# A change to a kernel

A Trainium2 kernel in raw Bass. Each change is traced through the code before it is run; then its result is given, and at the end why.

## The inputs

From the reference program:

~~~python
D_MODEL = 1024
BATCH = 1
SEQ = 512
DEPTH = 4
N_MIXERS = 3
EPS = 1e-6
N_GLA = (DEPTH + 2) // 3
N_SGU = (DEPTH + 1) // 3
N_FOX = DEPTH // 3
GLA_HEADS = 4
GLA_DK = D_MODEL // (2 * GLA_HEADS)
GLA_DV = D_MODEL // GLA_HEADS
GLA_KD = GLA_HEADS * GLA_DK
GLA_VD = GLA_HEADS * GLA_DV
GLA_RANK = 16
GLA_NORMALIZER = 16.0
GLA_CHUNK = 64
GLA_IN = 2 * GLA_KD + 2 * GLA_VD + GLA_RANK
SGU_WIDTH = D_MODEL
SGU_GROUPS = 4
SGU_GDIM = SGU_WIDTH // SGU_GROUPS
SGU_CHUNK = 128
SGU_IN = 3 * SGU_WIDTH
FOX_HEADS = 16
FOX_DH = 64
FOX_AD = FOX_HEADS * FOX_DH
FOX_BLOCK = 128
FOX_IN = 4 * FOX_AD + FOX_HEADS
FORGET_BIAS_INIT = 2.0
DEPTH_2 = 2
N_MIXERS_2 = 2
NEG_INF = -1e30
MIX_WIDTH = D_MODEL
TOK_WIDTH = 3 * MIX_WIDTH // 4
MEM_WIDTH = MIX_WIDTH // 4
DILATED_GROUPS = ((128, 1), (512, 4), (2048, 16))
ATT_HEAD_DIM = 64
ATT_HEADS = TOK_WIDTH // ATT_HEAD_DIM
HEADS_PER_GROUP = ATT_HEADS // len(DILATED_GROUPS)
BAND_BLOCK = 64
REL_BUCKETS = 32
REL_MAX_DIST = 1024
def setup_inputs(seed=0):
    out = dict(first_inputs(seed))
    for name, value in second_inputs(seed + 1).items():
        if name != "x":
            out[name + "_2"] = value
    return out
def setup_inputs(seed=0):
    import zlib
    import numpy as np
    out = dict(_drawn_inputs(seed))
    spreads = {}
    factors = {'fox_b_f': 75.176, 'dn_out_norm_2': 19.72, 'fox_g_q': 3.718, 'fox_g_k': 3.915}
    for name, (base, spread) in spreads.items():
        noise = np.random.default_rng([zlib.crc32(name.encode()), seed]).standard_normal(out[name].shape)
        drawn = base * np.exp(spread * noise) if base else spread * noise
        out[name] = jnp.asarray(drawn.astype(out[name].dtype))
    for name, factor in factors.items():
        out[name] = (out[name] * factor).astype(out[name].dtype)
    return out
~~~

## The kernel

This version passes the check below. Parts that the changes do not touch are left out, as marked.

~~~python
import itertools
from contextlib import ExitStack
import concourse.bass as bass
from concourse import mybir
F32 = mybir.dt.float32
F32R = mybir.dt.float32r
I8 = mybir.dt.int8
BF16 = mybir.dt.bfloat16
ALU = mybir.AluOpType
ACT = mybir.ActivationFunctionType
AX = mybir.AxisListType.X
P = 128
S = 512
TT = S // P
# ... lines 15 to 22 left out
GH, GDK, GDV = 4, 128, 256
# ... lines 24 to 26 left out
FH, FD = 16, 64
AH, AHG = 12, 4
DILS = (1, 4, 16)
HALF = 64
NBUCKET, MAXDIST = 32, 1024
MH, MD, ML = 4, 64, 256
NH = 6
# ... lines 34 to 41 left out
def program(nc, io, out):
    ctx = ExitStack()
    with ctx:
# ... lines 45 to 50 left out
        PS = ctx.enter_context(nc.psum_tensor("PS", [P, 8, 512], F32))
# ... lines 52 to 63 left out
        ident = sb("ident", [P, P])
        ones = sb("ones", [P, P])
        vrows = sb("vrows", [P, P])
        vcols = sb("vcols", [P, P])
        eps = sb("eps", [P, 1])
# ... lines 69 to 87 left out
        def then_dve(ins):
            own["dve"] += 1
            ins.then_inc(dve_own, 1)
            nc.vector.wait_ge(dve_own, own["dve"])
# ... lines 92 to 271 left out
        def pool_setup():
# ... lines 273 to 276 left out
            pool.memset(ones[:], 1.0).then_inc(consts, 1)
# ... lines 278 to 297 left out
        def pe_setup():
# ... lines 299 to 301 left out
            nc.tensor.transpose(PS[:, 7, 0:NVEC], vrows[0:NVEC, :], ident[0:NVEC, 0:NVEC]).then_inc(vecT_done, 1)
# ... lines 303 to 308 left out
        def dve_setup():
            nc.vector.memset(eps[:], EPS).then_inc(vcols_done, 1)
# ... lines 311 to 319 left out
        def act_bands():
            nc.scalar.wait_ge(vecT_done, 2)
            nc.scalar.activation(band.rows[:], PS[0:AHG, 4:7, :], ACT.Copy).then_inc(band_rows, 1)
            nc.scalar.wait_ge(band_rows, 1)
            nc.scalar.dma_start(scr_rows.rearrange("(g h) n -> h g n", h=AHG), band.rows[:]).then_inc(band_flat, 16)
# ... lines 325 to 347 left out
        start = region("start", xn=([P, TT, D],), mod=([P, 4, 4 * BW],), pad=([P, 2, BW],), tabs=([NBUCKET + 1, 3, 512],),
                       rows=([AHG, 3, 512],), table=([NBUCKET + 1, AH],))
# ... lines 350 to 382 left out
        def dve_mod_first():
# ... lines 384 to 386 left out
            for k in range(M0):
                if k % 2 == 0:
                    v.wait_ge(m0_landed[k // 2], 16)
                v.scalar_tensor_tensor(out=macc[:, 0:4 * BW], in0=first_mod[k // 2][:, k % 2, :], scalar=cond[:, k:k + 1],
                                       in1=macc[:, 0:4 * BW], op0=ALU.mult, op1=ALU.add).then_inc(m0_used, 1)
# ... lines 392 to 404 left out
        def dve_mod(s, lo, hi):
            for i in range(lo, min(hi, KT * len(mod_columns(s)))):
# ... lines 407 to 412 left out
                nc.vector.scalar_tensor_tensor(out=acc, in0=mraw[:, n % MS, 0, :], scalar=cond[:, i % KT:i % KT + 1], in1=acc,
                                               op0=ALU.mult, op1=ALU.add).then_inc(m_used, 1)
# ... lines 415 to 429 left out
        def dve_modfin(s, banks):
            v = PS[:, banks[0], 0:4 * KT].rearrange("p (j e) -> p j e", e=2)[:, :, 0]
            nc.vector.wait_ge(mfin, s + 1)
            if s < DEPTH:
                nc.vector.tensor_copy(modc[:, s % 2, 1, :], v[:, 0:KT])
                nc.vector.scalar_tensor_tensor(out=modc[:, s % 2, 0, :], in0=v[:, KT:2 * KT], scalar=1.0,
                                               in1=vcol("pre", KT * s), op0=ALU.add, op1=ALU.mult).then_inc(modc_done, 1)
# ... lines 437 to 450 left out
        def pre_act_rows(q, xw, src, nt):
            for t in range(nt):
# ... lines 453 to 455 left out
                nc.scalar.activation(q.st[:, 8 + t:9 + t], q.st[:, t:t + 1], ACT.Sqrt, bias=eps[:]).then_inc(q.pre.sd, 1)
        def pre_act_cols(q, scale, nt, place):
            for k in range(KT):
                if k == 0:
                    nc.scalar.wait_ge(q.pre.tr, q.tb + nt)
                if k >= 2:
                    nc.scalar.wait_ge(q.pre.split, q.kb + k - 1)
                nc.scalar.activation(hf[:, k % 2, 0:nt * P], place(k), ACT.Identity, scale=scale[:, k:k + 1],
                                     bias=0.0).then_inc(q.pre.hf, 1)
# ... lines 465 to 589 left out
        def trans_act(cur, nxt, L):
            a = nc.scalar
            n0 = TT * L
            def squares(t):
# ... lines 594 to 600 left out
                a.activation(stat[:, 28 + t:29 + t], stat[:, 16 + t:17 + t], ACT.Sqrt, bias=eps[:]).then_inc(trans.sd, 1)
            def xsquares(t):
# ... lines 603 to 609 left out
                a.activation(stat[:, 8 + t:9 + t], stat[:, t:t + 1], ACT.Sqrt, bias=eps[:]).then_inc(trans.sdx, 1)
            def spread(t):
# ... lines 612 to 616 left out
                for k in range(KT):
                    ins = a.activation(tmp[:, k * P:(k + 1) * P], PS[:, 2 * t + k // 4, (k % 4) * P:(k % 4 + 1) * P],
                                       ACT.Identity, scale=nxt.scale[:, k:k + 1],
                                       bias=nxt.bias[:, k:k + 1] if nxt.bias is not None else 0.0)
# ... lines 621 to 655 left out
        def trans_dve(cur, nxt, L):
            v = nc.vector
            n0 = TT * L
            def post(t):
# ... lines 660 to 670 left out
                v.tensor_tensor(x[:, t, :], x[:, t, :], y, ALU.add).then_inc(x_done, 1)
# ... lines 672 to 712 left out
        def gla_layer(i, j):
# ... lines 714 to 762 left out
            def pe():
                pe_ = nc.tensor
                def part(b, forms, c):
# ... lines 766 to 864 left out
            def act():
# ... lines 866 to 871 left out
                a.activation(r.qT[:], PS[:, 4:8, :], ACT.Copy, scale=float(GDK) ** -0.5).then_inc(ps_evac, 1)
# ... lines 873 to 880 left out
                a.activation(z_, z_, ACT.Ln, bias=1.0).then_inc(q.lab, 1)
# ... lines 882 to 894 left out
                def squares(g):
                    a.wait_ge(q.o, g + 1)
                    for t in range(TT):
                        then_act(a.activation(ajunk[:, 0:GDV], PS[:, 5 + t // 2, (t % 2) * GDV:(t % 2 + 1) * GDV], ACT.Square,
                                              scale=float(GDV) ** -0.5, accum_out=stat[:, 40 + t:41 + t]))
                    a.activation(stat[:, 44:48], stat[:, 40:44], ACT.Sqrt, bias=eps[:]).then_inc(q.rstd, 1)
                for h, g in heads:
                    for l in range(NE):
                        c = NE * g + l
                        a.wait_ge(q.e, c + 1)
                        a.activation(r.E[:, c % 2, :], r.E[:, c % 2, :], ACT.Exp, scale=1 / 16).then_inc(q.ex, 1)
# ... lines 906 to 918 left out
                        if l == 2:
# ... lines 920 to 923 left out
                            a.activation(r.dec[:], b_(h).rearrange("p (t s) -> p t s", t=TT)[:, :, P - 1], ACT.Exp,
                                         scale=1 / 16).then_inc(q.dec, 1)
                            a.activation(r.QX[:], b_(h), ACT.Exp, scale=1 / 16).then_inc(q.dec, 1)
# ... lines 927 to 935 left out
            def pool():
                p = nc.gpsimd
                pool_mod(i + 1, 28)
                for h, g in heads:
                    p.wait_ge(q.b_done, g + 1)
                    bt = b_(h).rearrange("p (t s) -> p t s", t=TT)
                    for l in range(NE):
# ... lines 943 to 951 left out
                        if l == 0:
                            p.tensor_tensor(e.rearrange("p (t s) -> p t s", t=TT),
                                            bt[:, :, P - 1:P].to_broadcast([P, TT, P]), bt, ALU.subtract).then_inc(q.e, 1)
# ... lines 955 to 966 left out
            def dve():
# ... lines 968 to 1009 left out
                for h, g in heads:
                    def copy_level(l):
                        c = NE * g + l
                        v.wait_ge(*((q.pe_e, c + 1) if l else (q.dg, g + 1)))
                        mask = ident[:].bitcast(mybir.dt.int32) if l == 0 else lvl[:, l - 1, :]
# ... lines 1015 to 1070 left out
        def sgu_layer(i, j):
# ... lines 1072 to 1100 left out
            def pe():
# ... lines 1102 to 1107 left out
                def part(b, c0, c1):
# ... lines 1109 to 1129 left out
                t_.matmul(PS[:, 5, :], ones[:], r.wsT[:].rearrange("p g t -> p (g t)"), start=True, stop=True).then_inc(q.wsT, 1)
                part(Z0, 2, 4)
                t_.wait_ge(q.vn, TT)
# ... lines 1133 to 1136 left out
                t_.wait_ge(q.gated, 4)
# ... lines 1138 to 1140 left out
                t_.wait_ge(q.gated, KT)
            def act():
                a = nc.scalar
                for n, b in enumerate(wb):
# ... lines 1145 to 1156 left out
                    if b is V1:
                        a.wait_ge(q.st_done, 1)
                        a.activation(r.rs[:], r.mv[:, :, 1], ACT.Sqrt).then_inc(q.lsd, 1)
            def pool():
                def mask():
# ... lines 1162 to 1165 left out
            def dve():
                v = nc.vector
                def mixed(k):
# ... lines 1169 to 1173 left out
                    v.tensor_tensor(r.usT[:, k, :], r.usT[:, k, :], h, ALU.mult).then_inc(q.gated, 1)
# ... lines 1175 to 1185 left out
                v.tensor_scalar(r.mv[:, :, 1], r.mv[:, :, 1], EPS, None, ALU.add).then_inc(q.st_done, 1)
# ... lines 1187 to 1191 left out
                for t in range(TT):
                    vt = r.v[:, t, :]
                    v.tensor_scalar(vt, vt, r.mv[:, t, 0:1], r.mv[:, t, 1:2], ALU.subtract, ALU.mult).then_inc(q.vn, 1)
# ... lines 1195 to 1210 left out
                v.wait_ge(q.gated, 4)
# ... lines 1212 to 1221 left out
                v.wait_ge(q.gated, KT)
# ... lines 1223 to 1236 left out
        def norm_heads(base, n_tiles, per, bank, banks, sums, sq, tile, gain, rows_at, spread):
            nr = per * n_tiles
            W = P // per
            rr, rhi, rlo = (z[0:nr] for z in rows_at)
            def pe():
                t_ = nc.tensor
                for n in range(n_tiles):
                    t_.wait_ge(lens.sq, base.sq + n + 1)
                    t_.matmul(PS[0:nr, bank, :], sums[:, nr - per * n:2 * nr - per * n], sq(n), start=n == 0,
                              stop=n == n_tiles - 1).then_inc(lens.sum, 1)
                t_.wait_ge(lens.rows, base.rows + 1)
# ... lines 1248 to 1252 left out
            def act(src):
                for n in range(n_tiles):
                    if n >= 2:
                        nc.scalar.wait_ge(lens.sum, base.sum + n - 1)
                    nc.scalar.activation(sq(n), src(n), ACT.Square, scale=float(W) ** -0.5 if per == 2 else 1.0).then_inc(lens.sq, 1)
                nc.scalar.wait_ge(lens.sum, base.sum + n_tiles)
                nc.scalar.activation(rr, PS[0:nr, bank, :], ACT.Sqrt, bias=eps[0:nr]).then_inc(lens.root, 1)
            def dve():
                v = nc.vector
                v.wait_ge(lens.root, base.root + 1)
                then_dve(v.reciprocal(rr, rr))
                then_dve(v.tensor_copy(rhi, rr))
                v.tensor_tensor(rlo, rr, rhi.bitcast(F32), ALU.subtract).then_inc(lens.rows, 1)
# ... lines 1266 to 1270 left out
        def fox_layer(i, j):
# ... lines 1272 to 1278 left out
            r = region(f"fox{j}", qT=([P, KT, S],), kT=([P, KT, S],), v=([P, TT, D],), szT=([P, KT, S],),
                       FR=([P, 4, S],), cm=([P, P],),
                       mask=([P, P], BF16), unit=([P, P], BF16), sums=([P, 4 * FH],), gains=([P, 8],),
# ... lines 1282 to 1304 left out
            def load():
# ... lines 1306 to 1321 left out
                for h in range(FH):
                    if h >= 4:
                        sp.wait_ge(q.ttr, 2 * TT * (h // 2 - 1))
                    sp.dma_start(r.FR[:, h % 4, :], bass.AP(decay_rows.tensor, h * S, [[0, P], [1, S]])).then_inc(FR_in[h % 4], 16)
                for n in range(ob.first + NS, ob.last + 1):
                    sp_chunk(n)
            def pe():
# ... lines 1329 to 1339 left out
                def scores(u):
                    for u2 in (u, u + 1):
                        h, t = units[u2]
                        rows = slice(FD * (h % 2), FD * (h % 2) + FD)
# ... lines 1344 to 1349 left out
                    for u2 in (u, u + 1):
                        t_.matmul(PS[:, u2 % 3, t * P:n], r.unit[:], r.mask[:], start=False, stop=True).then_inc(q.sc, 1)
# ... lines 1352 to 1359 left out
                def values(u):
# ... lines 1361 to 1365 left out
                    for k in range(t + 1):
                        for u2 in (u, u + 1):
                            h = units[u2][0]
                            rows = slice(FD * (h % 2), FD * (h % 2) + FD)
# ... lines 1370 to 1383 left out
            def act():
# ... lines 1385 to 1402 left out
                a.activation(z, z, ACT.Ln, bias=1.0).then_inc(q.lz, 1)
# ... lines 1404 to 1410 left out
                for u, (h, t) in enumerate(units):
                    a.wait_ge(q.ttr, u + 1)
                    p = pb(u)[:, 0:(t + 1) * P]
                    a.activation(p, p, ACT.Exp, scale=-1.0, bias=r.st[:, u % 3, 0:1], accum_out=r.st[:, u % 3, 1:2]).then_inc(q.ex, 1)
# ... lines 1415 to 1429 left out
            def dve():
# ... lines 1431 to 1445 left out
                v.tensor_tensor_scan(r.F, r.FR[0:FH, 1, :], r.F, 0.0, ALU.mult, ALU.add).then_inc(q.F_done, 1)
# ... lines 1447 to 1449 left out
                v.tensor_copy(r.mask[:], r.cm[:]).then_inc(q.cmb, 1)
                nh.dve()
                def scale(u):
# ... lines 1453 to 1464 left out
                for u, (h, t) in enumerate(units):
# ... lines 1466 to 1471 left out
                    v.tensor_tensor_reduce(out=pb(u)[:, 0:n], in0=PS[:, u % 3, 0:n], in1=r.FR[:, h % 4, 0:n], scale=-1.0,
                                           scalar=-NEG, op0=ALU.add, op1=ALU.min, accum_out=r.st[:, u % 3, 0:1]).then_inc(q.ttr, 1)
# ... lines 1474 to 1495 left out
        def softmax_units(units, u0, s0, p0, buf):
# ... lines 1497 to 1538 left out
            def act(out_view, between=None):
# ... lines 1540 to 1549 left out
                for u, w in enumerate(units):
                    a.wait_ge(su.ttr, w.u + 1)
                    p = Pb[:, w.u % 3, 0:w.n]
                    a.activation(p, p, ACT.Exp, scale=-1.0, bias=w.nm, accum_out=w.den).then_inc(su.ex, 1)
# ... lines 1554 to 1563 left out
            def dve(between=None):
                v = nc.vector
                def scale(w):
# ... lines 1567 to 1572 left out
                for u, w in enumerate(units):
# ... lines 1574 to 1576 left out
                    v.tensor_tensor_reduce(out=Pb[:, w.u % 3, 0:w.n], in0=PS[:, w.u % 3, 0:w.n], in1=w.bias, scale=-1.0,
                                           scalar=-NEG, op0=ALU.add, op1=ALU.min, accum_out=w.nm).then_inc(su.ttr, 1)
# ... lines 1579 to 1584 left out
        def memory_units(r):
            units = []
            for pair in range(MH // 2):
                for t, e in itertools.product(range(TT), range(2)):
                    h = 2 * pair + e
                    rows = slice(MD * e, MD * e + MD)
# ... lines 1591 to 1598 left out
        def att_layer(l):
# ... lines 1600 to 1636 left out
            for pair in range(AH // 2):
                for t, e in itertools.product(range(TT), range(2)):
                    h = 2 * pair + e
                    g, hh = h // AHG, h % AHG
                    rows = slice(64 * e, 64 * e + 64)
                    if g == 0:
                        lo, hi = max(t - 1, 0), min(t + 2, TT)
                        k = r.qk[rows, 6 + h // 2, lo * P:hi * P]
                        bias = r.B0[:, hh, (lo - t + 1) * P:(hi - t + 1) * P]
                        tiles = range(lo, hi)
                    else:
                        k = ORDER[g](r.qk[rows, 6 + h // 2, :], t)
                        bias = (r.B1, r.B2)[g - 1][:, hh, :]
# ... lines 1650 to 1682 left out
            def pe():
                t_ = nc.tensor
                def part(b, forms, c0, c1):
# ... lines 1686 to 1729 left out
                def natural_order():
                    for t in range(TT):
                        mm = t_.matmul(PS[:, 7, 64 * t:64 * t + 64], hf[:, 1, t * P:(t + 1) * P], r.nd[:, :, AHG:AH, :], start=True, stop=True)
                    mm.then_inc(q.rt, 1)
# ... lines 1734 to 1761 left out
            def act():
                a = nc.scalar
                a.wait_ge(band_out, 16 * AH)
                for h in range(AH):
                    g, hh = h // AHG, h % AHG
                    dst = (r.B0, r.B1, r.B2)[g][:, hh, :]
                    off = 127 if g == 0 else 255
                    n = 3 * P if g == 0 else P
                    a.dma_start(dst, bass.AP(scr[h].tensor, off, [[511, P], [1, n]])).then_inc(q.toe, 16)
# ... lines 1771 to 1775 left out
                a.activation(dst, src, ACT.Copy, scale=0.125).then_inc(ps_evac, 1)
# ... lines 1777 to 1801 left out
                def between(u):
# ... lines 1803 to 1806 left out
                    if u == NU + 2:
                        a.wait_ge(q.e1, 1)
                        a.activation(r.Ex, r.Ex, ACT.Exp, scale=-1.0).then_inc(q.e2, 1)
# ... lines 1810 to 1817 left out
            def dve():
# ... lines 1819 to 1828 left out
                def lowest():
                    v.wait_ge(q.rt, 1)
# ... lines 1831 to 1843 left out
                def weights():
# ... lines 1845 to 1849 left out
                    for g in range(3):
                        gs = slice(g * AHG, g * AHG + AHG)
                        ins = v.tensor_tensor(r.W[:, :, gs], r.Ex[:, :, gs], r.low, ALU.mult)
# ... lines 1853 to 1878 left out
        def ffn_layer(l, m):
# ... lines 1880 to 1882 left out
            r = region(f"ffn{m}", hi=([P, FT, S], F32R), lo=([P, FT, S], F32R), sg=([P, 2, S],))
# ... lines 1884 to 1889 left out
            q.modulated, q.scale, q.bias = None, vcol("ffn_pre", KT * m), None
# ... lines 1891 to 1933 left out
        def dn_layer(l):
            q = sig("dn", "conv gdve gact gcol mask gr prep eg D Dx nt at "
                    "vte qg ti head root ve rm free")
            q.nrm = lens.nrm
            UN = FH * TT + AH * TT + 2 * MH * TT
            B = Group(xm=UN, pc=UN, xe=UN, te=UN, tm=UN, ym=UN, ve=0, sd=FH * TT + 2 * MH * TT,
                                rm=0, vm=0, sm=AH // 2, rr=AH // 2, os=KT * (DEPTH + 1), kte=0)
            q.xm, q.pc, q.xe, q.te, q.tm, q.ym = su.sc, su.ttr, su.ex, su.pts, su.pt, su.pv
            q.sd = su.scl
            q.vm, q.sm, q.rr, q.os, q.kte = att_s.bandm, att_s.wrow, att_s.wb, operand_split, att_s.bands
# ... lines 1944 to 1946 left out
            HP = NH
            NL = len(LEVELS)
            r, f_, m_, d_ = overlays(
                "dn", dict(qkvT=([P, 3 * HP, S],), szT=([P, HP, S],), oT=([P, 2, S],), low=([P, TT, 24],),
                           par=([P, 2, 12],), z=([P, TT, 12],), g=([P, TT, 12],), beta=([P, TT, 12],), nbeta=([P, TT, 12],),
                           G=([P, 2, TT, NH],), nE=([P, 2, TT, NH],), L=([P, TT, 12],), eL=([P, TT, 12],),
                           kd=([P, TT, 12],), eps=([P, 1],), tri=([P, 2, P],), cm=([P, 2, P],), zr=([P, P], F32R), sums=([P, 4 * NH],)),
                dict(xn=([P, 2, D],), raw=([P, 2, D],)),
# ... lines 1955 to 1961 stand in the diff
            q.xn = region("dnx", xn=([P, TT, D],)).xn
            mem_raw, mem_n = f_.raw[:], f_.xn[:]
            tile = lambda n: r.qkvT[:, HP * (n % 2) + n // 2, :]
            nh = norm_heads(Group(sq=L0, sum=2 * L0, root=1, rows=1, nrm=L0), 2 * NH, 1, 2, (0, 1), r.sums,
                            lambda n: d_.AT[:, 0, n % 2, :], tile, lambda n: 1.0 if n % 2 else float(P) ** -0.5,
                            (d_.TT[:, 0, 0, :], hT_hi[:, 5, :], hT_lo[:, 5, :]),
                            lambda n: identr[0:2 * NH, n:n + 1].to_broadcast([2 * NH, P]))
# ... lines 1969 to 1977 left out
            q.modulated, q.scale, q.bias = None, vcol("mix_pre", KT), None
# ... lines 1979 to 1987 left out
            def cs(c):
                return slice(c * P, (c + 1) * P)
            def mixed(a, lv, c, n=1):
# ... lines 1991 to 1993 left out
                return bass.AP(at.tensor, at.offset, [list(at.ap[0])] + chunk + [[2 * s, P // (2 * s)], [S + s, 2], [1, s]])
            def nth(h, lv, g):
                return 2 * ((NL - 1) * h + lv - 1) + g + 1
            def joined(h, lv, g=0):
                return B.pc + (2 * NL - 1) * h + (2 * lv + g if lv else 1)
            def invert_pe(h, lv, hop):
                t_ = nc.tensor
                g = hop % 2
                TTh, Tm, NT, M = d_.TT[:, h % 2], Tms[h % 2], NTs[h % 2], Ms[h % 2]
                if hop < 2:
                    t_.wait_ge(q.pc, joined(h, lv - 1, g))
                    if lv == 1 and g == 0:
                        t_.wait_ge(q.te, B.te + h + 1)
                    for c in (2 * g, 2 * g + 1):
                        mm = t_.matmul(PS[:, g, P * (c % 2):P * (c % 2) + P], NT[:, cs(c)], mixed(Tm, lv, c), start=True, stop=True)
                    if lv < NL - 1:
                        for c in (2 * g, 2 * g + 1):
                            mm = t_.matmul(PS[:, g, 256 + P * (c % 2):256 + P * (c % 2) + P], M[:, cs(c)], mixed(TTh, lv, c),
                                           start=True, stop=True)
                    mm.then_inc(q.xm, 1)
                else:
                    t_.wait_ge(q.xe, B.xe + nth(h, lv, g))
# ... lines 2016 to 2020 left out
                        mm = t_.matmul(PS[:, 2 + g, 256 + P * (c % 2):256 + P * (c % 2) + P], XZ[:, g, P * (c % 2):P * (c % 2) + P],
                                       mixed(TTh, lv, c), start=True, stop=True)
                    mm.then_inc(q.ym, 1)
            def decay_pe(n, d):
                t_ = nc.tensor
# ... lines 2026 to 2032 stand in the diff
                mm.then_inc(q.gr, 1)
            def products_pe(n, m):
                t_ = nc.tensor
                if m == 0:
                    t_.wait_ge(q.eg, 2 * n + 2)
                for c in range(TT):
                    mm = t_.matmul(PS[:, (7, 4)[m], cs(c)], r.qkvT[:, HP + n, cs(c)], r.qkvT[:, (HP + n, n)[m], cs(c)], start=True, stop=True)
                mm.then_inc(q.prep, 1)
            def rows_pe(n, m):
                t_ = nc.tensor
                if m:
                    t_.wait_ge(q.vte, n + 1)
# ... lines 2045 to 2050 stand in the diff
                for c in range(TT):
                    mm = t_.transpose(PS[:, 7, cs(c)], NTs[n % 2][:, cs(c)], ident[:])
                mm.then_inc(q.tm, 1)
            def recur_pe(h, c, hop):
                t_ = nc.tensor
                for d in range(2):
                    cc = cs(c if d == 0 else TT - 1 - c)
                    i = (TT * h + c) * 2 + d
                    j = ((TT - 1) * h + c - 1) * 2 + d
# ... lines 2060 to 2066 stand in the diff
                        if c:
                            t_.wait_ge(q.sd, B.sd + j + 1)
                            t_.matmul(PS[:, 4 + d, 0:P], r.qkvT[:, HP + h, cc], d_.S[:, d, :], start=True, stop=True).then_inc(q.rm, 1)
                            qg = r.qkvT[:, h, cc] if d == 0 else d_.qg[:, h % 2, cc]
                            t_.matmul(PS[:, 6, cc], d_.S[:, d, :], qg, start=False, stop=False)
                    elif hop == 1:
                        if c:
                            t_.wait_ge(q.rr, B.rr + j + 1)
                        elif d == 0:
                            t_.wait_ge(q.pc, joined(h, NL - 1, 1))
                            t_.wait_ge(q.at, 2 * h + 2)
                            t_.wait_ge(q.kte, B.kte + h + 1)
                        rhs = d_.r[:, d, :] if c else d_.v[:, h % 2, cc]
                        t_.matmul(PS[:, 4 + d, P:2 * P], d_.TT[:, h % 2, 1 - d, cc], rhs, start=True, stop=True).then_inc(q.vm, 1)
                    else:
                        t_.wait_ge(q.ve, B.ve + i + 1)
                        if c < TT - 1:
                            kd = r.qkvT[:, 2 * HP + h, cc] if d == 0 else d_.ks[:, h % 2, cc]
                            t_.matmul(PS[:, 4 + d, 2 * P:3 * P], kd, d_.vn[:, d, :], start=True, stop=True).then_inc(q.sm, 1)
                        mm = t_.matmul(PS[:, 6, cc], d_.vn[:, d, :], d_.AT[:, h % 2, d, cc], start=False, stop=c == TT - 1 and d == 1)
                        if c == TT - 1 and d == 1:
                            mm.then_inc(q.head, 1)
            def pe():
# ... lines 2090 to 2096 left out
                for t in range(TT):
                    mm = t_.transpose(PS[:, 0, 32 * t:32 * t + 24], gateT[:, t * P:(t + 1) * P], ident[0:24, 0:24])
# ... lines 2099 to 2106 left out
                t_.wait_ge(q.mask, 4)
                for d in range(2):
                    t_.matmul(PS[:, 7, 24 * d:24 * d + 24], r.tri[:, d, :], r.g[:, :, NH * d:NH * d + NH], start=True, stop=True)
                t_.matmul(PS[:, 7, 48:96], ones[:], r.g[:], start=True, stop=True).then_inc(q.gcol, 1)
                mem.pe([(q.mask, 4)])
# ... lines 2112 to 2114 left out
                decay_pe(0, 0)
                decay_pe(0, 1)
                t_.wait_ge(q.nrm, L0 + 2 * NH)
                for m in range(2):
                    products_pe(0, m)
                rows_pe(0, 0)
                upright_pe(0)
                rows_pe(0, 1)
                for h in range(NH + 1):
# ... lines 2124 to 2133 stand in the diff
                                if lv == 5 and hop == 1:
                                    products_pe(n, 1)
                                    rows_pe(n, 0)
# ... lines 2137 to 2151 stand in the diff
            def act():
                a = nc.scalar
                for n, b in zip(kinds, wb):
                    act_feed(ahead(b))
                    a.wait_ge(w_used, b.last + 1)
                    s = bank_set(b)
# ... lines 2158 to 2165 left out
                    elif n == 5:
                        dst, src = evac_pair(b, 0, 4, r.szT[:, 2:6, :])
                        a.activation(dst, src, ACT.Silu).then_inc(ps_evac, 1)
                    else:
                        a.activation(m_.qm[:], PS[:, s:s + 2, :], ACT.Copy, scale=0.125).then_inc(ps_evac, 1)
# ... lines 2171 to 2174 left out
                then_act(a.activation(r.g[:], r.g[:], ACT.Exp, scale=-1.0))
                a.activation(r.par[:, 0, :], r.par[:, 0, :], ACT.Exp)
                a.activation(r.g[:], r.g[:], ACT.Ln, bias=1.0).then_inc(q.gact, 1)
# ... lines 2178 to 2191 left out
                def decay_act(n, d):
# ... lines 2193 to 2196 left out
                    a.activation(d_.eb[:] if d else ajunk[:], PS[:, 7, :], ACT.Exp).then_inc(q.eg, 1)
                    a.activation(decay(n, d), decay(n, d), ACT.Exp).then_inc(q.Dx, 1)
                def values_act(n):
                    a.wait_ge(q.prep, 4 * n + 3)
                    a.activation(d_.v[:, n % 2, :], PS[:, 5, :], ACT.Copy).then_inc(q.vte, 1)
                def upright_act(n):
                    a.wait_ge(q.tm, B.tm + n + 1)
                    a.wait_ge(q.at, 2 * n + 1)
                    a.activation(Ms[n % 2], PS[:, 7, :], ACT.Copy).then_inc(q.te, 1)
                def keys_act(n):
                    a.wait_ge(q.prep, 4 * n + 4)
                    for d in range(2):
                        kd = (r.qkvT[:, 2 * HP + n, :], d_.ks[:, n % 2, :])[d]
                        for c in range(TT):
                            ins = a.activation(kd[:, cs(c)], PS[:, 5, cs(c)], ACT.Identity,
                                               scale=r.kd[:, c, NH * d + n:NH * d + n + 1])
                    ins.then_inc(q.kte, 1)
                def recur_act(k, step):
                    for d in range(2):
                        c = step if d == 0 else TT - 1 - step
                        a.wait_ge(q.vm, B.vm + (TT * k + step) * 2 + d + 1)
                        a.activation(d_.vn[:, d, :], PS[:, 4 + d, P:2 * P], ACT.Identity,
                                     scale=r.beta[:, c, NH * d + k:NH * d + k + 1]).then_inc(q.ve, 1)
# ... lines 2220 to 2224 left out
                for h in range(NH + 1):
                    n = h + 1
                    for lv in range(1, NL):
                        if h < NH:
                            for g in range(2):
                                m = 512 if lv < NL - 1 else 256
                                a.wait_ge(q.xm, B.xm + nth(h, lv, g))
                                a.activation(XZ[:, g, 0:m], PS[:, g, 0:m], ACT.Copy).then_inc(q.xe, 1)
                        if h and lv <= TT:
                            recur_act(h - 1, lv - 1)
                        if n < NH:
                            if lv == 2 or lv == 3:
                                decay_act(n, lv - 2)
                            if lv == 5:
                                values_act(n)
# ... lines 2240 to 2253 stand in the diff
                p.wait_ge(*q.region_free)
                p.dma_start(r.par[:, 0, :], bass.AP(io["dn_a_log_2"].tensor, 0, [[0, P], [1, 12]])).then_inc(mem_x.landed, 16)
                p.dma_start(r.par[:, 1, :], bass.AP(io["dn_dt_bias_2"].tensor, 0, [[0, P], [1, 12]])).then_inc(mem_x.landed, 16)
                p.dma_start(mem_raw, io["mem_2"].rearrange("a (t p) d -> p (a t) d", p=P)).then_inc(mem_x.landed, 16)
                p.memset(r.eps[:], EPS)
                p.memset(m_.zero[:], 0.0)
                p.memset(m_.mst[:], 0.0).then_inc(q.mask, 1)
# ... lines 2261 to 2263 left out
                ins.then_inc(q.mask, 1)
                for d, sgn in ((0, 1), (1, -1)):
# ... lines 2266 to 2269 left out
                    p.affine_select(out=r.cm[:, d, :], in_=r.cm[:, d, :], compare_op=ALU.is_ge, fill=NEG, base=0,
                                    pattern=[[sgn, P]], channel_multiplier=-sgn).then_inc(q.mask, 1)
                p.wait_ge(su.po, 10)
                for n in range(NH):
                    if n >= 2:
                        p.wait_ge(q.xm, B.xm + nth(n - 2, NL - 1, 1))
                    for d in range(2):
                        ins = p.tensor_copy(Tms[n % 2][:, d, :].rearrange("p (c s) -> p c s", c=TT),
# ... lines 2278 to 2284 stand in the diff
                        ins = p.tensor_copy(d_.TT[:, n % 2, d, :].rearrange("p (c s) -> p c s", c=TT),
                                            ident[:].unsqueeze(1).to_broadcast([P, TT, P]))
                    ins.then_inc(q.ti, 1)
                    p.wait_ge(q.eg, 2 * n + 2)
                    p.wait_ge(q.nrm, L0 + 2 * n + 1)
                    p.tensor_tensor(d_.qg[:, n % 2, :], d_.eb[:], r.qkvT[:, n, :], ALU.mult).then_inc(q.qg, 1)
# ... lines 2291 to 2293 left out
            def dve():
# ... lines 2295 to 2297 left out
                for n, b in zip(kinds, wb):
# ... lines 2299 to 2303 left out
                    for tap in (2, 0, 1, 3, 4):
                        o = tap - CONV // 2
                        lo, hi = max(0, -o), S - max(0, o)
                        for j in range(tiles):
# ... lines 2308 to 2313 left out
                            else:
                                v.wait_ge(q.conv, step - tiles + 1)
                                ins = v.scalar_tensor_tensor(out=dst, in0=src, scalar=wc, in1=dst, op0=ALU.mult, op1=ALU.add)
# ... lines 2317 to 2325 left out
                for d in range(2):
                    v.tensor_tensor(r.z[:, :, NH * d:NH * d + NH], r.low[:, :, 12 * d:12 * d + NH],
                                    r.par[:, 1:2, NH * d:NH * d + NH].to_broadcast([P, TT, NH]), ALU.add).then_inc(q.gdve, 1)
                then_dve(v.memset(r.sums[:], 0.0))
                v.memset(r.sums[:, 2 * NH:2 * NH + 1], 1.0)
                v.tensor_scalar(r.zr[:], ident[:], 0.0, None, ALU.mult)
                v.wait_ge(q.gact, 1)
                then_dve(v.scalar_tensor_tensor(out=r.g[:], in0=r.z[:], scalar=0.0, in1=r.g[:], op0=ALU.max, op1=ALU.add))
                v.tensor_scalar(r.nbeta[:], r.beta[:], -1.0, None, ALU.mult)
                v.scalar_tensor_tensor(out=r.g[:], in0=r.g[:], scalar=-1.0, in1=r.par[:, 0:1, :].to_broadcast([P, TT, 12]),
# ... lines 2336 to 2342 left out
                for d in range(2):
                    ins = v.tensor_tensor(r.kd[:, :, NH * d:NH * d + NH], r.L[:, :, NH * d:NH * d + NH], r.G[:, d, :, :], ALU.subtract)
# ... lines 2345 to 2350 left out
                v.wait_ge(q.nrm, L0 + 2 * NH)
                def decay_dve(n, d):
                    v.wait_ge(q.gr, 2 * n + d + 1)
                    for c in range(TT):
                        ins = v.scalar_tensor_tensor(out=decay(n, d)[:, cs(c)], in0=PS[:, 7, cs(c)],
# ... lines 2356 to 2391 stand in the diff
                    for g in range(2):
                        v.wait_ge(q.ym, B.ym + nth(h, lv, g))
                        new = [PS[:, 2 + g, m:m + 256].rearrange("p (c b h s) -> p c b h s", c=2, h=2, s=s) for m in (0, 256)]
                        if lv < NL - 1:
                            v.copy_predicated(mixed(Tms[h % 2], lv, 2 * g, 2), mask, new[0])
                        v.copy_predicated(mixed(d_.TT[:, h % 2], lv, 2 * g, 2), mask, new[1]).then_inc(q.pc, 1)
                def residual_dve(k, step):
                    for d in range(2):
                        c = step if d == 0 else TT - 1 - step
                        v.wait_ge(q.rm, B.rm + ((TT - 1) * k + step - 1) * 2 + d + 1)
                        v.scalar_tensor_tensor(out=d_.r[:, d, :], in0=PS[:, 4 + d, 0:P], scalar=r.nE[:, d, c, k:k + 1],
                                               in1=d_.v[:, k % 2, cs(c)], op0=ALU.mult, op1=ALU.add).then_inc(q.rr, 1)
                def state_dve(k, step):
                    for d in range(2):
                        c = step if d == 0 else TT - 1 - step
                        j = ((TT - 1) * k + step) * 2 + d
                        v.wait_ge(q.sm, B.sm + j + 1)
                        new = PS[:, 4 + d, 2 * P:3 * P]
                        if step == 0:
                            v.tensor_copy(d_.S[:, d, :], new).then_inc(q.sd, 1)
                        else:
                            v.wait_ge(q.sd, B.sd + j - 1)
                            v.scalar_tensor_tensor(out=d_.S[:, d, :], in0=d_.S[:, d, :],
                                                   scalar=r.eL[:, c, NH * d + k:NH * d + k + 1], in1=new,
                                                   op0=ALU.mult, op1=ALU.add).then_inc(q.sd, 1)
# ... lines 2417 to 2462 stand in the diff
                    v.tensor_tensor(hT_lo[:, 6 + n, :], r.oT[:, n, :], hT_hi[:, 6 + n, :].bitcast(F32), ALU.subtract).then_inc(q.os, 1)
            return Group(q=q, load=load, pe=pe, act=act, pool=pool, dve=dve)
        LAYER = [lambda: gla_layer(0, 0), lambda: sgu_layer(1, 0), lambda: fox_layer(2, 0),
                 lambda: gla_layer(3, 1), lambda: att_layer(4), lambda: ffn_layer(5, 0),
                 lambda: dn_layer(6), lambda: ffn_layer(7, 1)]
# ... lines 2468 to 2532 left out
def kernel(**inputs):
# ... lines 2534 to 2544 left out
    out = nc.dram_tensor("out_x", (1, S, D), F32, kind="ExternalOutput").ap()
    program(nc, io, out)
    return run(nc, [arrays], core_ids=[0]).results[0]["out_x"]
~~~

## The check

Each version is built for the chip and then run in the instruction-level simulator with its race detector on. The run must end, and the outputs must be finite and agree with the reference within bounds. A version can fail by a data race, a semaphore race, a deadlock, NaN or inf, wrong values, a read of memory that it has not written, or a refusal by the build. The simulator fills memory that was never written with NaN and refuses most reads of bytes that still belong to an earlier tile.

## Change 1, to the kernel above

~~~diff
--- before.py
+++ after.py
@@ -1955,7 +1955,7 @@
                 dict(hi=([P, KT, ML], F32R), lo=([P, KT, ML], F32R), qm=([P, 2, S],), mk=([P, 2, ML],), mv=([P, 2, ML],), zero=([P, ML],), P=([P, 3, ML],),
                      PT=([P, 2, ML],), mst=([P, 4, 4],)),
                 dict(v=([P, 2, S],), TT=([P, 2, 2, S],), AT=([P, 2, 2, S],), qg=([P, 2, S],), ks=([P, 2, S],),
-                     W=([P, S],), eb=([P, S],), S=([P, 2, P],), r=([P, 2, P],), vn=([P, 2, P],), sq=([P, S],)))
+                     W=([P, S],), eb=([P, S],), S=([P, 2, P],), r=([P, 2, P],), vn=([P, 2, P],), sq=([P, S],), rt=([P, TT],)))
             NTs, Ms = (d_.W[:], hT_a[:, 5, :]), (hT_b[:, 4, :], hT_b[:, 5, :])
             Tms, XZ = (hT_a[:, 6:8, :], hf), hT_b[:, 6:8, :]
             decay = lambda n, d: hT_a[:, 4, :] if d else Ms[n % 2]
@@ -2026,7 +2026,7 @@
                 if d:
                     t_.wait_ge(q.eg, 2 * n + 1)
                 elif n >= 3:
-                    t_.wait_ge(q.root, 2 * n - 4)
+                    t_.wait_ge(q.free, 2 * n - 4)
                 for c in range(TT):
                     mm = t_.matmul(PS[:, 7, cs(c)], r.g[:, c, NH * d + n:NH * d + n + 1].to_broadcast([P, P]),
                                    r.tri[:, d, :], start=True, stop=True)
@@ -2045,6 +2045,21 @@
                 for c in range(TT):
                     mm = t_.transpose(PS[:, 5, cs(c)], r.qkvT[:, (2 * HP + n, HP + n)[m], cs(c)], ident[:])
                 mm.then_inc(q.prep, 1)
+            def sums_pe(k):
+                t_ = nc.tensor
+                t_.wait_ge(q.root, 3 * k + 1)
+                t_.wait_ge(q.free, 2 * k + 1)
+                for c in range(TT):
+                    mm = t_.matmul(PS[:, 6, c:c + 1], d_.sq[:, cs(c)], ones[:, 0:1], start=True, stop=True)
+                mm.then_inc(q.head, 1)
+            def spread_pe(k):
+                t_ = nc.tensor
+                t_.wait_ge(q.root, 3 * k + 3)
+                if k < NH - 2:
+                    t_.wait_ge(q.te, B.te + k + 3)
+                for c in range(TT):
+                    mm = t_.matmul(PS[:, 7, cs(c)], d_.rt[:, c:c + 1].to_broadcast([P, P]), ident[:], start=True, stop=True)
+                mm.then_inc(q.head, 1)
             def upright_pe(n):
                 t_ = nc.tensor
                 t_.wait_ge(q.nt, n + 1)
@@ -2060,7 +2075,7 @@
                     if hop == 0:
                         if c == 0 and d == 0:
                             if h:
-                                t_.wait_ge(q.free, h)
+                                t_.wait_ge(q.root, 3 * h - 1)
                             t_.matmul(PS[:, 6, :], r.zr[0:1, :], r.zr[0:1, 0:1].to_broadcast([1, S]), start=True, stop=False)
                         if c == 1 and d == 0:
                             t_.wait_ge(q.qg, 2 * h + 2)
@@ -2124,10 +2139,14 @@
                     n = h + 1
                     for lv in range(1, NL):
                         for hop in range(4):
+                            if h and lv <= TT and hop:
+                                recur_pe(h - 1, lv - 1, hop - 1)
                             if h < NH:
                                 invert_pe(h, lv, hop)
-                            if h and lv <= TT and hop:
-                                recur_pe(h - 1, lv - 1, hop - 1)
+                            if h >= 2 and lv == 1 and hop == 1:
+                                spread_pe(h - 2)
+                            if h and lv == 6 and hop == 1:
+                                sums_pe(h - 1)
                             if n < NH:
                                 if lv == 4 and hop == 2:
                                     products_pe(n, 0)
@@ -2137,15 +2156,12 @@
                                 if lv == 6 and hop == 1:
                                     rows_pe(n, 1)
                         if n < NH:
-                            if lv == 2 or lv == 3:
-                                decay_pe(n, lv - 2)
+                            if lv == 1 or lv == 2:
+                                decay_pe(n, lv - 1)
                             if lv == 5:
                                 upright_pe(n)
-                        if h and lv == 6:
-                            t_.wait_ge(q.root, 2 * h - 1)
-                            if n < NH:
-                                t_.wait_ge(q.te, B.te + n + 1)
-                            t_.matmul(PS[:, 7, :], ones[:], d_.sq[:], start=True, stop=True).then_inc(q.head, 1)
+                    if h == NH:
+                        spread_pe(h - 1)
                 t_.wait_ge(q.os, B.os + KT)
             def conv_done(n):
                 return 20 * (n + 1) if n < 4 else 90
@@ -2240,14 +2256,14 @@
                             if lv == 6:
                                 upright_act(n)
                                 keys_act(n)
+                        if h and lv == 6:
+                            a.wait_ge(q.head, 3 * h - 1)
+                            a.activation(d_.rt[:], PS[:, 6, 0:TT], ACT.Sqrt, scale=1.0 / P, bias=r.eps[:]).then_inc(q.root, 1)
                         if h and lv == TT:
-                            a.wait_ge(q.head, 2 * h - 1)
+                            a.wait_ge(q.head, 3 * h - 2)
                             if h > 1:
                                 a.wait_ge(q.os, B.os + h - 1)
                             a.activation(d_.sq[:], PS[:, 6, :], ACT.Square).then_inc(q.root, 1)
-                        if h and lv == 6:
-                            a.wait_ge(q.head, 2 * h)
-                            a.activation(d_.sq[:], PS[:, 7, :], ACT.Sqrt, scale=1.0 / P, bias=r.eps[:]).then_inc(q.root, 1)
             def pool():
                 p = nc.gpsimd
                 pool_gain(l, io["norm_mix_post_2"][1:2])
@@ -2278,7 +2294,7 @@
                                             ident[:].unsqueeze(1).to_broadcast([P, TT, P]))
                     ins.then_inc(q.ti, 1)
                     if n >= 2:
-                        p.wait_ge(q.head, 2 * n - 3)
+                        p.wait_ge(q.head, 3 * n - 5)
                     elif n == 0:
                         p.wait_ge(q.nrm, L0 + 1)
                     for d in range(2):
@@ -2356,36 +2372,38 @@
                                                      scalar=r.G[:, d, c, n:n + 1], in1=r.cm[:, d, :],
                                                      op0=ALU.subtract, op1=ALU.add)
                     ins.then_inc(q.D, 1)
-                def weigh_dve(n):
+                def weigh_dve(n, d):
                     W = NTs[n % 2]
-                    v.wait_ge(q.Dx, 2 * n + 1)
+                    v.wait_ge(q.Dx, 2 * n + d + 1)
                     for c in range(TT):
-                        ins = v.tensor_scalar(W[:, cs(c)], decay(n, 0)[:, cs(c)], r.nbeta[:, c, n:n + 1], None, ALU.mult)
+                        if d == 0:
+                            ins = v.tensor_scalar(W[:, cs(c)], decay(n, 0)[:, cs(c)], r.nbeta[:, c, n:n + 1], None, ALU.mult)
+                        else:
+                            ins = v.scalar_tensor_tensor(out=W[:, cs(c)], in0=decay(n, 1)[:, cs(c)],
+                                                         scalar=r.nbeta[:, c, NH + n:NH + n + 1], in1=W[:, cs(c)],
+                                                         op0=ALU.mult, op1=ALU.add)
                     then_dve(ins)
-                    v.wait_ge(q.Dx, 2 * n + 2)
-                    for c in range(TT):
-                        ins = v.scalar_tensor_tensor(out=W[:, cs(c)], in0=decay(n, 1)[:, cs(c)],
-                                                     scalar=r.nbeta[:, c, NH + n:NH + n + 1], in1=W[:, cs(c)],
-                                                     op0=ALU.mult, op1=ALU.add)
-                    then_dve(ins)
-                def products_dve(n):
+                def keys_dve(n):
                     v.wait_ge(q.prep, 4 * n + 1)
                     v.tensor_tensor(NTs[n % 2], NTs[n % 2], PS[:, 7, :], ALU.mult).then_inc(q.nt, 1)
+                def queries_dve(n):
                     v.wait_ge(q.prep, 4 * n + 2)
                     for d in range(2):
                         v.tensor_tensor(d_.AT[:, n % 2, d, :], decay(n, d), PS[:, 4, :], ALU.mult).then_inc(q.at, 1)
-                def neighbours_dve(n):
+                def neighbours_dve(n, side):
                     mask = lvl[:, 0, :].rearrange("p (b h) -> p b h", h=2).unsqueeze(1).to_broadcast([P, TT, P // 2, 2])
-                    v.wait_ge(q.ti, 2 * n + 2)
-                    v.wait_ge(q.nt, n + 1)
+                    if side == 0:
+                        v.wait_ge(q.ti, 2 * n + 2)
+                        v.wait_ge(q.nt, n + 1)
+                        into, off = d_.TT[:, n % 2], NTs[n % 2]
+                    else:
+                        v.wait_ge(q.te, B.te + n + 1)
+                        into, off = Tms[n % 2], Ms[n % 2]
                     for e in range(2):
-                        rows = d_.TT[:, n % 2, e, :].rearrange("p (c b h) -> p c b h", c=TT, h=2)[:, :, :, e]
-                        v.copy_predicated(rows, mask[:, :, :, e], NTs[n % 2].rearrange("p (c b h) -> p c b h", c=TT, h=2)[:, :, :, e])
-                    v.wait_ge(q.te, B.te + n + 1)
-                    for e in range(2):
-                        rows = Tms[n % 2][:, e, :].rearrange("p (c b h) -> p c b h", c=TT, h=2)[:, :, :, e]
-                        ins = v.copy_predicated(rows, mask[:, :, :, e], Ms[n % 2].rearrange("p (c b h) -> p c b h", c=TT, h=2)[:, :, :, e])
-                    ins.then_inc(q.pc, 1)
+                        rows = into[:, e, :].rearrange("p (c b h) -> p c b h", c=TT, h=2)[:, :, :, e]
+                        ins = v.copy_predicated(rows, mask[:, :, :, e], off.rearrange("p (c b h) -> p c b h", c=TT, h=2)[:, :, :, e])
+                    if side:
+                        ins.then_inc(q.pc, 1)
                 def level_dve(h, lv):
                     s = LEVELS[lv]
                     mask = lvl[:, lv, :].rearrange("p (b h s) -> p b h s", h=2, s=s).unsqueeze(1).to_broadcast([P, 2, P // (2 * s), 2, s])
@@ -2417,46 +2435,59 @@
                 def gate_dve(k, part):
                     gated = r.szT[:, k, :]
                     if part == 0:
-                        v.wait_ge(q.root, 2 * k + 1)
+                        v.wait_ge(q.root, 3 * k + 1)
                         v.scalar_tensor_tensor(out=gated, in0=PS[:, 6, :], scalar=conv_cols[:, NCONV - 1:NCONV],
                                                in1=gated, op0=ALU.mult, op1=ALU.mult).then_inc(q.free, 1)
                     elif part == 1:
-                        v.wait_ge(q.root, 2 * k + 2)
-                        then_dve(v.reciprocal(d_.sq[:], d_.sq[:]))
+                        v.wait_ge(q.root, 3 * k + 2)
+                        v.reciprocal(d_.rt[:], d_.rt[:]).then_inc(q.root, 1)
+                    elif part == 2:
+                        v.wait_ge(q.head, 3 * k + 3)
+                        v.wait_ge(q.free, 2 * k + 1)
+                        v.tensor_tensor(gated, gated, PS[:, 7, :], ALU.mult).then_inc(q.free, 1)
                     else:
-                        v.wait_ge(q.free, k + 1)
-                        then_dve(v.tensor_tensor(gated, gated, d_.sq[:], ALU.mult))
+                        v.wait_ge(q.free, 2 * k + 2)
                         then_dve(v.tensor_copy(hT_hi[:, k, :], gated))
                         v.tensor_tensor(hT_lo[:, k, :], gated, hT_hi[:, k, :].bitcast(F32), ALU.subtract).then_inc(q.os, 1)
                         v.wait_ge(q.os, B.os + k + 1)
                 for d in range(2):
                     decay_dve(0, d)
-                weigh_dve(0)
-                products_dve(0)
-                neighbours_dve(0)
+                for d in range(2):
+                    weigh_dve(0, d)
+                keys_dve(0)
+                queries_dve(0)
+                for side in range(2):
+                    neighbours_dve(0, side)
                 for h in range(NH + 1):
                     n, k = h + 1, h - 1
                     for lv in range(1, NL):
-                        if n < NH and (lv == 3 or lv == 4):
-                            decay_dve(n, lv - 3)
                         if h and 2 <= lv <= TT:
                             residual_dve(k, lv - 1)
-                        if h and lv == 5:
-                            gate_dve(k, 0)
+                        if h >= 2 and lv <= 2:
+                            gate_dve(k - 1, lv + 1)
+                        if n < NH:
+                            if lv == 2 or lv == 3:
+                                decay_dve(n, lv - 2)
+                            if lv == 4 or lv == 5:
+                                weigh_dve(n, lv - 4)
+                            if lv == 5:
+                                keys_dve(n)
+                            if lv == 6:
+                                neighbours_dve(n, 0)
                         if h < NH:
                             level_dve(h, lv)
                         if h and lv < TT:
                             state_dve(k, lv - 1)
-                        if h >= 2 and lv <= 2:
-                            gate_dve(k - 1, lv)
+                        if h and lv == 5:
+                            gate_dve(k, 0)
                         if n < NH:
-                            if lv == 4:
-                                weigh_dve(n)
                             if lv == 5:
-                                products_dve(n)
+                                queries_dve(n)
                             if lv == 6:
-                                neighbours_dve(n)
-                for part in (1, 2):
+                                neighbours_dve(n, 1)
+                        if h and lv == 6:
+                            gate_dve(k, 1)
+                for part in (2, 3):
                     gate_dve(NH - 1, part)
                 for n in range(2):
                     then_dve(v.tensor_copy(hT_hi[:, 6 + n, :], r.oT[:, n, :]))
~~~

### Trace

1. Hunks in order.
- Overlay `d_` gains `rt=([P, TT],)`.
- `decay_pe`, `d == 0`, `n >= 3`: waits `q.free >= 2n-4` in place of `q.root >= 2n-4`; writes bank 7.
- New `sums_pe` (bank 6 columns 0:4, reads `d_.sq`, `ones[:, 0:1]`) and `spread_pe` (bank 7, reads `d_.rt`); each increments `q.head`.
- `recur_pe` zeroing of bank 6 waits `q.root >= 3h-1`.
- PE loop: `recur_pe` before `invert_pe`; `spread_pe(h-2)` at lv 1 hop 1; `sums_pe(h-1)` at lv 6 hop 1.
- `decay_pe` moves from lv 2/3 to lv 1/2; the bank 7 `ones` matmul and its two waits go; `spread_pe(NH-1)` last.
- ACT: Sqrt from bank 6 into `d_.rt`; `q.head` targets rescaled. `decay_act` stays at lv 2/3.
- Pool: `q.head >= 3n-5`.
- DVE: `weigh_dve`, `products_dve`, `neighbours_dve` split.
- DVE: four-part `gate_dve`; loop reordered.

2. Counts per head k. `q.head`: recurrence end 3k+1, `sums_pe` 3k+2, `spread_pe` 3k+3. On PE, recur(k) ends at trip h=k+1 lv 4, sums(k) at lv 6, spread(k) at h=k+2 lv 1, before recur(k+1) ends at lv 4. `q.root`: Square 3k+1, Sqrt 3k+2, reciprocal 3k+3; the Sqrt needs sums, which needs the Square, and Square(k+1) needs head 3k+4, after spread(k), which waited `root >= 3k+3`. `q.free`: part 0 gives 2k+1, part 2 gives 2k+2, both on DVE in that order. With k=h-1, Square waits 3h-2=3k+1 and Sqrt 3h-1=3k+2. Pool n=2 waits 1, recur(0) end; n=5 waits 10, recur(3) end. NL-1 is taken as 6 from `lv == 6`; `LEVELS` is left out. The counts agree.

3. Bank 6. `sums_pe(k)` overwrites columns 0:4 after `root >= 3k+1` (Square read) and `free >= 2k+1` (part 0 read). Shapes: `d_.sq[:, cs(c)]` is [128,128], `ones[:, 0:1]` [128,1], output [128,1] fp32. The four `start=True` matmuls each overwrite their own column; the Trainium skill, "PSUM — Partial Sum Buffer", states that `first_mm` clears bits and leaves data, so columns 0..3 all survive. The zeroing for head h waits `root >= 3h-1` = Sqrt(h-1), the last reader. Square and part 0 are separated by `v.wait_ge(q.root, 3 * k + 1)`.

4. `d_.rt` and `d_.sq`. Sqrt writes `rt` first, reciprocal follows on `root >= 3k+2`, `spread_pe` reads on 3k+3. Sqrt(k+1) waits head 3k+5, past spread(k). Square(k+1) waits 3k+4, past sums(k). The spread output is out[m,s] = rt[s,c], the per-token factor on all partitions, matching `gated` in part 2.

5. Bank 7: `spread_pe(k)` against earlier readers. The previous reader is `upright_act(k+2)`, incrementing `te` to `B.te+k+3`; that is the wait for k=0..3. For k=4 the last upright is n=5; spread(3) waited `B.te+6` earlier on PE. Does spread(4) overwrite spread(3) before part 2 of head 3 reads it? It waits `root >= 15`, reciprocal(4), a chain through sums(4) with `free >= 9`, beyond 8. Spread(5) likewise passes `free >= 11`.

6. Bank 7: `decay_pe(n, 0)` at end of lv 1, trip h=n-1. For n>=3 spread(n-3) precedes it in the same level; part 2 of head n-3 gives `free = 2n-4`: n=3 waits 2, n=5 waits 6. On DVE part 2 sits at lv 1 before `level_dve(h, 1)` and needs only hop 1 of PE, so no cycle forms.
For n=1, 2 there is no wait in `decay_pe`. Is `upright_act(n-1)` finished? `invert_pe(h, 1, 0)` waits `q.te >= B.te + h + 1` just before, which covers it, and `keys_dve(n-1)` through `upright_pe`'s `q.nt` wait.

7. Bank 7: `decay_pe(n, 1)` at end of lv 2 waits `eg >= 2n+1`. The readers of decay 0 are `decay_dve(n, 0)` at DVE lv 2 and the Exp in `decay_act(n, 0)`. The head of `decay_act` (lines 2193 to 2196) is left out; its second Exp consumes what `decay_dve` wrote, and the level waits give a printed order as well: PE hop 2 at lv 2 waits ACT copies and, for h >= 1, `rr` from `residual_dve`, which DVE issues before `decay_dve(n, 0)`, so the DVE read is ordered by `eg` alone, whose preceding waits are not printed. That wait is unchanged by the diff.

8. Is there a cycle at lv 2? ACT lv 2: XZ copies, `recur_act(h-1, 1)`, `decay_act(n, 0)`. PE: `recur_pe` hop 1 waits `rr` from `residual_dve`, first on DVE lv 2, needing `rm` from PE hop 1. DVE then runs part 3, `decay_dve(n, 0)` (needs `gr`, issued end of lv 1), `level_dve`. PE issues decay 1 after hop 3. DVE lv 3: `residual_dve` needs PE lv 3 hop 1, after decay 1, which needs only ACT lv 2. `decay_act(n, 1)` follows `recur_act` at lv 3; `decay_dve(n, 1)` precedes `level_dve(h, 3)`. Every wait has a producer earlier in its queue.

9. `recur_pe` before `invert_pe`. At lv 1, `recur_pe(h-1, 0, 0)` waits Sqrt(h-2), issued at ACT lv 6 of trip h-1 after `upright_act`, `keys_act`; sums(h-2) came at lv 6 hop 1 and needs part 0 at DVE lv 5, after `level_dve(·,5)`. `recur_act` stands after the XZ copies on ACT; PE hop 3 waits `ve`, whose `vm` came at hop 2 and the copies at hops 0, 1. This resolves.

10. `products_pe(n, 0)` at lv 4 hop 2 writes bank 7 after `eg >= 2n+2`. `keys_dve(n)` at lv 5 waits `prep >= 4n+1` and follows `weigh_dve(n, 1)`, whose `then_dve` orders the `NTs` write. `upright_pe(n)` at end of lv 5 waits `nt`. `weigh_dve(n, 0)` now precedes `level_dve(h, 4)`; it writes `NTs[n % 2]`, last read by `invert_pe(n-2, …)` and covered by DVE's earlier `ym` waits.

11. Bank 4 and `Ms`. `products_pe(n, 1)` at lv 5 hop 1 writes all of bank 4. ACT's last read there is `recur_act` step 3, and PE waited `ve` at lv 4 hop 3. `queries_dve(n)` now runs after `level_dve(h, 5)` and part 0; `upright_act` waits `at >= 2n+1` before overwriting `Ms[n % 2]`, which is `decay(n, 0)`. The next write to bank 4 is recur(n-1) hop 1, which waits `at >= 2(n-1)+2` only. Does `queries_dve(n)` finish first? PE passed `invert_pe(n, 1, 0)` waiting `pc` from `neighbours_dve(n, 1)`, later on DVE and behind `te`, which covers d=0; the d=1 read precedes that increment on the same FIFO queue. `hT_a[:, 4, :]` rewriting by `decay_dve(n+1, 1)` follows waits on PE that descend from that `pc`.

12. `AT[:, n % 2]` written at lv 5 was read by recur(n-2), ending lv 4; part 0 waits `root >= 3k+1`, past head 3k+1, just before. `decay_dve(n, 0)` at lv 2 overwrites `Ms[n % 2]`, last read by `invert_pe(n-2)`, long covered. `neighbours_dve(n, 0)` writes `TT[n % 2]` after `ti >= 2n+2`; Pool needs only recur(n-2) end.

13. `hT_hi[:, k]` in part 3: `nh` uses `hT_hi[:, 5]` before the loop. Whether `hT_a`, `hT_b` alias `hT_hi`, `hT_lo` is left out; part 3 stays at lv 2 of trip k+2, moved ahead of `level_dve`, and k=4, 5 fall at h=6 or later, after the inversions.

14. Weighing. Semaphore counts, bank 6 and bank 7 turns, and the queue order all trace without a fault in the printed lines; `rt` adds 16 bytes per partition. The riskiest new access is `decay_pe(n, 0)` overwriting bank 7 in the same level as `spread_pe(n-3)`, closed by `t_.wait_ge(q.free, 2 * n - 4)`. Residual risk lies in the unprinted head of `decay_act` and the one-column fp32 matmul. The forecast is a pass.

Verdict before the run: it passes the check (chance of passing: 72 in 100).

### Result

The version failed with a data race.

~~~text
PsumBankConflict: PSUM bank conflict (core 0): PE WRITE(PS) and the earlier Activation READ(PS) both use PSUM bank 5, partitions 0-31, and nothing orders them: the earlier instruction is Activation instruction #1254 and engine PE is only synchronized with Activation instructions through #1246.
Prior Instruction I-4392 : ACT Activation out=[dt.float32@dn_ks_set+896:[[1024, 128], [1, 128]]] in=[dt.float32@PS_set+2944:[[4096, 128], [1, 128]], 0, dt.float32@dn_kd_set+43:[[48, 128], [1, 1]], 0] func=ActivationFunctionType.Identity  update:S[att_bands]++1
Current Instruction I-15341 :  PE Matmult out=[dt.float32@PS_set+2688:[[4096, 128], [1, 128]]] in=[dt.float32@dn_v_set+384:[[1024, 128], [1, 128]], dt.float32@dn_TT_set+384:[[2048, 128], [1, 128]]] start_tensor_calc=True stop_tensor_calc=True tile_size=(128, 128) tile_position=(0, 0)  update:S[att_bandm]++1
~~~

## Trying a fix

PE's write to PS+2688 (bank 5, columns 128:256) is `recur_pe` hop 1 for c=0, d=1. The Activation read at PS+2944, scale at kd+43, is `keys_act(1)`, d=1, c=3. Head 0's `t_.wait_ge(q.kte, B.kte + h + 1)` covers only `keys_act(0)`. In the old order `invert_pe(1, 1, 2)` preceded this write; its `xe` wait put ACT past `keys_act(1)`. Moving `recur_pe` ahead of `invert_pe` lost that; PE then holds only `te`, incremented eight activations before the read. Step 11 examined bank 4 alone. The first bank 5 write of each head must await the next head's keys. Raising the `kte` target supplies this at that write, for every head, and keeps the new order. `min` is needed because the last head has no successor.

~~~diff
--- before.py
+++ after.py
@@ -2091,5 +2091,5 @@
                             t_.wait_ge(q.pc, joined(h, NL - 1, 1))
                             t_.wait_ge(q.at, 2 * h + 2)
-                            t_.wait_ge(q.kte, B.kte + h + 1)
+                            t_.wait_ge(q.kte, B.kte + min(h + 2, NH))
                         rhs = d_.r[:, d, :] if c else d_.v[:, h % 2, cc]
                         t_.matmul(PS[:, 4 + d, P:2 * P], d_.TT[:, h % 2, 1 - d, cc], rhs, start=True, stop=True).then_inc(q.vm, 1)
~~~

The last increment of `keys_act(h+1)` now precedes the first writes to bank 5 of head h, and the target ends at NH, the number of key calls. ACT issues those keys at lv 6 of the preceding trip, fed by `rows_pe` of that trip, so no cycle forms. Bank 4 stays ordered by the `pc` wait of `invert_pe` hop 0. The remaining risk is a second fault, hidden so far, in the moved bank 7 accesses or unprinted waits. Chance of passing: 83 in 100.

The patched version passed the check.

The pass confirms that the raised target closes the reported race and that no other failure shows. It does not try the patched version on a chip. It is a cure: the wait names the ACT read itself. It gives up no part of the change. Head 0 again waits for head 1's keys, as the old order had it do; for heads 1 to 4 the wait adds nothing beyond `q.root >= 3 * h - 1`. The call of `keys_act(0)` stands in left-out lines, so the number of key calls rests on them; for the last head the target `NH` equals the old one, so it asks for no further increment.

## Why change 1 failed

The Trainium skill, "PSUM — Partial Sum Buffer", states that two engines on one bank and quadrant collide even at different columns. A chip would be harmed if the accesses overlap (not run), and the matmul also overwrites keys that `keys_act(1)` reads at `cs(1)`. In the changed version heads 1 to 4 are still covered by `q.root >= 3 * h - 1`, a wait that `if h:` skips for head 0.

The trace in hindsight. No step visited bank 5. Step 9, "`recur_pe` before `invert_pe`", tested the swap only for deadlock and closed with "This resolves". It did not ask what the waits inside `invert_pe` had ordered for `recur_pe`.

Its statement "At lv 1, `recur_pe(h-1, 0, 0)` waits Sqrt(h-2)" is false for trip h=1, where `if h:` skips the wait. That is the failing trip.

Step 11 followed "The next write to bank 4" and no other bank, although the same line, `PS[:, 4 + d, P:2 * P]`, writes bank 5 for d=1. Its "waits `at >= 2(n-1)+2` only" is also wrong: `q.pc` and `q.kte` waits stand beside it.

Setting `q.kte, B.kte + h + 1` against the printed `PS[:, 5, cs(c)]` read in `keys_act(n)` would have shown the count one head short. Step 14's claim that "the queue order all trace without a fault in the printed lines" is therefore false: the swap, the `q.kte` wait and the bank 5 read are all printed.

Step 7's "the level waits give a printed order as well" is contradicted by its own next words, "ordered by `eg` alone"; this played no part in the failure.

To carry over. When two calls on one engine swap order, list the waits that the call moved forward no longer stands behind, and recheck all that it touches against the other engines: what it writes against their last reads and writes, what it reads against their last writes, and in PSUM every access by bank and quadrant (each value of an index such as `4 + d`). Run the first trip separately where a wait sits under `if h:`.
